# A change to a kernel

A Trainium2 kernel in raw Bass. Each change is traced through the code before it is run; then its result is given, and at the end why.

## The inputs

From the reference program:

~~~python
D_MODEL = 1024
BATCH = 1
SEQ = 512
DEPTH = 1
HEAD_DIM = 64
SB_HEADS = 8
SA_HEADS = 8
SA_KV_HEADS = 2
IDX_HEADS = 8
IDX_DIM = 32
TOPK_MAX = 256
Q_BLOCK = 128
D_FF = 4 * D_MODEL
EPS = 1e-6
SB_W = SB_HEADS * HEAD_DIM
SA_QW = SA_HEADS * HEAD_DIM
SA_KVW = SA_KV_HEADS * HEAD_DIM
IDX_QW = IDX_HEADS * IDX_DIM
SPLIT_SIZES = (SB_W, SB_W, SB_W, SA_QW, SA_KVW, SA_KVW, IDX_QW, IDX_DIM, IDX_HEADS, D_MODEL, D_MODEL)
PROJ_W = SB_W * 3 + SA_QW + 2 * SA_KVW + IDX_QW + IDX_DIM + IDX_HEADS + 2 * D_MODEL
kernel_name = "hybrid_stickbreak_dsa_gated_block"
_drawn_inputs = setup_inputs
def setup_inputs(seed: int = 0) -> dict:
    key = jax.random.key(seed)
    ks = jax.random.split(key, 16)
    L = DEPTH
    def nrm(k, shape, fan_in):
        return jax.random.normal(k, shape, jnp.float32) * (fan_in ** -0.5)
    def gain(k, shape):
        return 1.0 + 0.02 * jax.random.normal(k, shape, jnp.float32)
    return {
        "x": jax.random.normal(ks[0], (BATCH, SEQ, D_MODEL), jnp.float32),
        "norm_mix": gain(ks[1], (L, D_MODEL)),
        "w_in": nrm(ks[2], (L, D_MODEL, PROJ_W), D_MODEL),
        "q_norm_sb": gain(ks[3], (L, HEAD_DIM)),
        "k_norm_sb": gain(ks[4], (L, HEAD_DIM)),
        "q_norm_sa": gain(ks[5], (L, HEAD_DIM)),
        "k_norm_sa": gain(ks[6], (L, HEAD_DIM)),
        "w_branch_sb": nrm(ks[7], (L, SB_W, D_MODEL), SB_W),
        "w_branch_sa": nrm(ks[8], (L, SA_QW, D_MODEL), SA_QW),
        "w_out": nrm(ks[9], (L, D_MODEL, D_MODEL), D_MODEL),
        "norm_mlp": gain(ks[10], (L, D_MODEL)),
        "w_ff1": nrm(ks[11], (L, D_MODEL, D_FF), D_MODEL),
        "w_ff2": nrm(ks[12], (L, D_FF, D_MODEL), D_FF),
    }
def setup_inputs(seed=0):
    import zlib
    import numpy as np
    out = dict(_drawn_inputs(seed))
    spreads = {}
    factors = {'q_norm_sb': 8.0, 'k_norm_sb': 8.0, 'q_norm_sa': 8.0, 'k_norm_sa': 8.0, 'norm_mlp': 3.367}
    for name, (base, spread) in spreads.items():
        noise = np.random.default_rng([zlib.crc32(name.encode()), seed]).standard_normal(out[name].shape)
        drawn = base * np.exp(spread * noise) if base else spread * noise
        out[name] = __import__('jax').numpy.asarray(drawn.astype(out[name].dtype))
    for name, factor in factors.items():
        out[name] = (out[name] * factor).astype(out[name].dtype)
    return out
~~~

## The kernel

This version passes the check below. Parts that the changes do not touch are left out, as marked.

~~~python
from contextlib import ExitStack
import concourse.bass as bass
from concourse import mybir
ALU = mybir.AluOpType
ACT = mybir.ActivationFunctionType
AX = mybir.AxisListType
F32 = mybir.dt.float32
F32R = mybir.dt.float32r
I32 = mybir.dt.int32
BF16 = mybir.dt.bfloat16
P = 128
S = 512
D = 1024
FF = 4 * D
TB = S // P
KD = D // P
HD = 64
# ... lines 18 to 28 left out
RAW, CUT, SLAB = 4, 2, 2048
GROUPS = [C_KVI, C_QSB, C_KSB, C_QSA, C_VSB]
KVI, QSB, KSB, QSA, VSB = range(5)
SL_PROJ = 0
SL_GATE = SL_PROJ + 2 * len(GROUPS)
SL_BR = SL_GATE + 8
SL_OUT = SL_BR + 4
SL_FF = SL_OUT + 4
# ... lines 37 to 44 stand in the diff
def block_kernel(nc, x, norm_mix, w_in, q_norm_sb, k_norm_sb, q_norm_sa, k_norm_sa,
                 w_branch_sb, w_branch_sa, w_out, norm_mlp, w_ff1, w_ff2, out):
    ctx = ExitStack()
    with ctx:
        def sb(name, shape, dt, where=ctx):
            return where.enter_context(nc.sbuf_tensor(name, shape, dt))
        def sem(name):
            return ctx.enter_context(nc.semaphore(name))
# ... lines 53 to 117 left out
        xres = x_tok
        SQ = 8
        xn2 = [slot(8, 2), slot(10, 2)]
        hid = qo_sb[:, 0:4, :]
        hid_e, hid_o = hid[:, 0::2, :], hid[:, 1::2, :]
        h11, h21, h12, h22 = (t[:, :, a:a + 256] for t in (hid_e, hid_o) for a in (0, 256))
        sums = qo_sb[:, 4:8, :].rearrange("p q (j t) -> p q j t", j=2)
        sum_of = {S1: sums[:, 0], S2: sums[:, 1], S3: sums[:, 2], S4: sums[:, 3]}
        left = {A11: h11, A12: h12, A22: h22, **sum_of}
        left_hi, left_lo = (t[:, 0:7, :].rearrange("p q (j t) -> p q j t", j=2) for t in (a_hi, a_lo))
        raw_f, raw_w = [raw[:, (SL_FF + j) % RAW, :] for j in (0, 1)], [raw[:, (SL_FF + j) % RAW, :] for j in (2, 3)]
        b11, b12, b21, b22 = (r.rearrange("p (j n c) -> p n j c", j=2, n=2)[:, n] for r in raw_w for n in (0, 1))
        def pair(t):
            return t.rearrange("p (j c) -> p j c", j=2)
        t1, t2 = (pair(qT_sa[:, 2 * j:2 * j + 2, :].rearrange("p a b -> p (a b)")) for j in (0, 1))
        t3, t4 = pair(slot(10, 2)), t2
        right = {A11: b11, S2: t2, A12: b21, S1: t1, S4: b22, S3: t3, A22: t4}
        zsum = [slot(8), slot(9)]
        home3 = [(pair(cut3_hi[:, a:a + 1024]), pair(cut3_lo[:, a:a + 1024])) for a in (0, 1024)] + [
# ... lines 137 to 144 stand in the diff
        q_parts = [t[:, 0:2 * S].rearrange("p (a b) -> p a b", a=2) for t in (sp_hi, sp_lo)]
        k_parts = [slot(3).bitcast(F32R), slot(4).bitcast(F32R)]
        q_in, k_in = gates[:, 8:16, :], slot(5)
        kw_raw = lg[:, 0, 0:320].rearrange("p (k c) -> p k c", k=KD)
        mix_row = lg[0:1, 1, 0:D]
# ... lines 150 to 163 left out
        ps = ctx.enter_context(nc.psum_tensor("ps", [P, 8 * S], F32))
        def bank(j, a=0, b=S):
            return ps[:, j * S + a:j * S + b]
# ... lines 167 to 252 left out
        f1_done = sem("f1_done")
        f1_relu = sem("f1_relu")
        f1_sq = sem("f1_sq")
        s_made = sem("s_made")
        l_hi = sem("l_hi")
        l_lo = sem("l_lo")
        t_made = sem("t_made")
        r_hi = sem("r_hi")
        r_lo = sem("r_lo")
# ... lines 262 to 273 stand in the diff
        x_d = x[0]
        win, wsb, wsa, wout, wf1, wf2 = w_in[0], w_branch_sb[0], w_branch_sa[0], w_out[0], w_ff1[0], w_ff2[0]
        def slab_source(i):
            if i < SL_GATE:
# ... lines 278 to 281 left out
            if i < SL_OUT:
                q = i - SL_BR
                c0 = 512 * (q // 2)
                if q % 2 == 0:
                    return [(0, P, 4, rows(wsb, 0, 4, c0, 512))]
                return [(64 * g, 64, 4, wsa[256 * g:256 * g + 256, c0:c0 + 512].rearrange("(r d) c -> d r c", d=HD))
# ... lines 288 to 303 left out
        def ff_arrived(j, g):
            return raw_in[(SL_FF + j) % RAW], 16 * g + slab_arrived(SL_FF - RAW + j)[1] + 16
        def ff_slab(n, half):
            if isinstance(n, int) and n == 0 and half == 0:
# ... lines 308 to 314 stand in the diff
        def act_cut(i, part=0, parts=1):
            if part == 0:
                nc.scalar.wait_ge(*slab_arrived(i))
                if i >= CUT:
                    nc.scalar.wait_ge(*slab_used(i - CUT))
            w = SLAB // parts
            cut = nc.scalar.activation(cut_slot(i, cut_hi, part, parts), raw[:, i % RAW, part * w:(part + 1) * w], ACT.Copy)
            if part == parts - 1:
                cut.then_inc(hi_done, 1)
        def dve_cut(i, part=0, parts=1):
            nc.vector.wait_ge(hi_done, i + 1)
            w = SLAB // parts
            cut = nc.vector.tensor_tensor(cut_slot(i, cut_lo, part, parts), raw[:, i % RAW, part * w:(part + 1) * w],
                                          cut_slot(i, cut_hi, part, parts).bitcast(F32), ALU.subtract)
            if part == parts - 1:
# ... lines 330 to 350 left out
        def _(sp):
            def load(i):
                if i >= RAW:
                    sp.wait_ge(lo_done, i - RAW + 1)
                if i == RAW + 1:
                    sp.wait_ge(half_cut, 2)
                for p0, np_, nk, src in slab_source(i):
                    dst = raw[p0:p0 + np_, i % RAW, :].rearrange("p (k c) -> p k c", k=nk)
                    sp.dma_start(dst, src).then_inc(raw_in[i % RAW], 16)
            sp.dma_start(x_tok[:, 0, :], x_d[0:P, :]).then_inc(x_in[0], 16)
            def load_half(i, hf):
                dst = raw[:, i, :].rearrange("p (k c) -> p k c", k=4)
                sp.dma_start(dst[:, 2 * hf:2 * hf + 2, :], rows(win, 512 * i + 256 * hf, 2, GROUPS[KVI], 512)
                             ).then_inc(raw_in[i] if hf else half_in[i], 16)
            load_half(0, 0)
            sp.dma_start(x_tok[:, 1, :], x_d[P:2 * P, :]).then_inc(x_in[1], 16)
# ... lines 367 to 369 left out
            for m in range(2, TB):
                sp.dma_start(x_tok[:, m, :], x_d[m * P:(m + 1) * P, :]).then_inc(x_in[m], 16)
# ... lines 372 to 374 left out
            sp.dma_start(kw_raw, rows(win, 0, 8, C_KW, 40)).then_inc(kw_in, 16)
            for i in range(2, 6):
                load(i)
            sp.wait_ge(kix_out, 1)
            for quad in range(4):
                p = slice(IXD * quad, IXD * quad + IXD)
                sp.dma_start(k_in[p, :], k_parts[quad % 2][0:IXD, :].bitcast(F32)).then_inc(ix_stacked, 16)
            sp.wait_ge(tr_out, 4)
# ... lines 383 to 389 left out
            for m in range(TB):
                sp.wait_ge(mg_cut, 4 * (m // 2) + 4)
                if m == 2:
                    sp.dma_start(mlp_gain, norm_mlp.to_broadcast([P, D])).then_inc(mlp_gain_in, 16)
                sp.dma_start(xres[:, m, :], x_d[m * P:(m + 1) * P, :]).then_inc(x2_in[m], 16)
# ... lines 395 to 404 left out
            for half in range(2):
                sp.wait_ge(lo_done, SL_FF - RAW + half + 1)
                load_f(0, half)
            for half in range(2):
                sp.wait_ge(lo_done, SL_FF - 2 + half + 1)
                load_w(0, half)
            sp.wait_ge(f_lo, 1)
            load_f(1, 0)
            sp.wait_ge(f_lo, 2)
            load_f(1, 1)
            def load_round(g, f0=True, rest=True):
                if f0:
                    sp.wait_ge(f_lo, 2 * g + 3)
                    load_f(g + 2, 0)
                if rest:
                    sp.wait_ge(r_lo, 7 * g + 1)
                    load_w(g + 1, 0)
                    if f0:
                        sp.wait_ge(f_lo, 2 * g + 4)
                        load_f(g + 2, 1)
                    sp.wait_ge(r_lo, 7 * g + 5)
                    load_w(g + 1, 1)
            load_round(0)
# ... lines 428 to 435 stand in the diff
        def _(pool):
            count = [0]
            def link(ins):
                count[0] += 1
# ... lines 440 to 458 left out
            for m in range(TB):
                if m == 2:
                    pool.wait_ge(half_hi, 2)
                    pool.wait_ge(half_cut, 1)
                    pool.tensor_tensor(cut_slot(1, cut_lo, 0, 2), raw[:, 1, 0:SLAB // 2],
                                       cut_slot(1, cut_hi, 0, 2).bitcast(F32), ALU.subtract).then_inc(half_cut, 1)
# ... lines 465 to 489 left out
            for n in range(32):
                b, w = n // 8, (n // 8 + 1) * P
                bias = sa_bias[n % 4][:, 0:w]
                if n == 4:
                    for i in range(SL_GATE + 2, SL_GATE + 5):
                        pool.wait_ge(hi_done, i + 1)
                        pool.wait_ge(lo_done, i)
                        pool.tensor_tensor(cut_lo[:, i % CUT, :], raw[:, i % RAW, :], cut_hi[:, i % CUT, :].bitcast(F32),
                                           ALU.subtract).then_inc(lo_done, 1)
                if n >= 4:
                    pool.wait_ge(smax_done, n - 3)
                if n % 8 == 0:
# ... lines 502 to 504 left out
                    pool.tensor_tensor(bias, bias, topmask[b], ALU.add).then_inc(bias_done, 1)
# ... lines 506 to 509 left out
            for f in range(8):
                pool.wait_ge(br_out, 8 * (f // 4) + 4 + f % 4 + 1)
                pool.tensor_tensor(gates[:, f, :], gates[:, f, :], gates[:, 8 + f, :], ALU.add).then_inc(mg_sum, 1)
            for m in range(TB):
                rows_rsqrt(TB + m)
            def left_low(g, q):
                pool.wait_ge(l_hi, 7 * g + HI.index(q) + 1)
                return pool.tensor_tensor(left_lo[:, q], left[q], left_hi[:, q].bitcast(F32), ALU.subtract).then_inc(l_lo, 1)
            def left_parts(g, first=False):
                if not first:
                    pool.wait_ge(l_lo, 7 * g)
                    pool.wait_ge(s_made, 4 * g)
                pool.wait_ge(f1_sq, 4 * g + 4)
                pool.tensor_tensor(sum_of[S1], h21, h22, ALU.add).then_inc(s_made, 1)
                left_low(g, A11)
                pool.wait_ge(s_made, 4 * g + 1)
                pool.tensor_tensor(sum_of[S2], sum_of[S1], h11, ALU.subtract).then_inc(s_made, 1)
                left_low(g, S2)
                pool.tensor_tensor(sum_of[S3], h11, h21, ALU.subtract).then_inc(s_made, 1)
                pool.wait_ge(s_made, 4 * g + 2)
                pool.tensor_tensor(sum_of[S4], h12, sum_of[S2], ALU.subtract).then_inc(s_made, 1)
                for q in (A12, S1, S4, S3, A22):
                    left_low(g, q)
# ... lines 533 to 541 stand in the diff
            def norm_square(m, src, junk):
                A(junk, src, ACT.Square, accum_out=row_ss[:, m:m + 1]).then_inc(row_sq, 1)
            def norm_hi(u, dst):
                m, hf = divmod(u % 8, 2)
                act.wait_ge(nt_done, u + 1)
                A(dst[:, 4 * hf:4 * hf + 4, m * P:(m + 1) * P],
                  bank(4 + u % 2).rearrange("p (a b) -> p a b", a=4), ACT.Copy).then_inc(nt_hi, 1)
            def act_half(i):
# ... lines 550 to 554 left out
                A(cut_slot(i, cut_hi, 0, 2), raw[:, i, 0:SLAB // 2], ACT.Copy).then_inc(half_hi, 1)
# ... lines 556 to 578 left out
            A(gain[:, :], bank(7, 0, 4), ACT.Copy).then_inc(gain_ready, 1)
            act.wait_ge(gain_ready, 1)
            for j in (0, 2):
                A(gain[:, j:j + 1], gain[:, j:j + 1], ACT.Copy, scale=HD ** -0.5).then_inc(gain_ready, 1)
            act.wait_ge(kw_in, 16)
            A(kw_hi, kw_raw, ACT.Copy).then_inc(kw_hi_done, 1)
            def square(n):
                g, m = divmod(n, TB)
                act.wait_ge(proj_done, n + 1)
                if n >= 1:
                    act.wait_ge(ss_done, n)
                w = P if g == KVI else S
                A(slot(2)[:, 0:w], bank(m, 0, w), ACT.Square).then_inc(sq_done, 1)
            def turned(n):
# ... lines 593 to 595 left out
                if g == KVI:
                    A(k_sa[:, t], bank(b, 0, P), ACT.Copy, scale=gain[:, 3:4])
                    A(q_parts[0][:, :, t], bank(b, P, 3 * P).rearrange("p (a b) -> p a b", a=2),
                      ACT.Copy).then_inc(qix_hi, 1)
                else:
                    dst, gj = {QSB: (q_sb, 0), KSB: (kT_sb, 1), QSA: (qT_sa, 2)}[g]
                    A(dst[:, :, t], bank(b).rearrange("p (a b) -> p a b", a=4), ACT.Copy,
                      scale=gain[:, gj:gj + 1]).then_inc(tr_out, 1)
            def index_start():
# ... lines 605 to 608 left out
                A(q_stack[:, 0:4, :], q_in[:, 0:4, :], ACT.Copy).then_inc(ix_ready, 1)
# ... lines 610 to 688 left out
            for n in range(32 + 2):
# ... lines 690 to 694 left out
                if n >= 2:
# ... lines 696 to 702 left out
                    A(pT[u % 2][:, q % 2, 0:b + 1, q % 4 // 2, :],
                      bank(2 + q % 2, 0, (b + 1) * P).rearrange("p (a b) -> p a b", b=P), ACT.Copy).then_inc(pt_out, 1)
# ... lines 705 to 715 left out
            for c in range(8):
                if c == 4:
                    act.wait_ge(osa_out, 8)
                A(b_hi[:, c, :], (oT_sb if c < 4 else qT_sa)[:, c % 4, :], ACT.Copy).then_inc(o_hi, 1)
# ... lines 720 to 722 left out
            for q in range(4):
                if q < 4:
                    act_cut(SL_BR + 2 + q)
                if q % 2:
                    for j in range(4):
                        f = 4 * (q // 2) + j
                        act.wait_ge(mg_sum, f + 1)
                        A(a_hi[:, f, :], gates[:, f, :], ACT.Copy).then_inc(mg_hi, 1)
            act_cut(SL_OUT + 2)
            act_cut(SL_OUT + 3)
            def f_high(n, half):
                act.wait_ge(*ff_arrived(half, n))
                A(ff_slab(n, half)[0], raw_f[half], ACT.Copy).then_inc(f_hi, 1)
            def f_high_part(k):
                act.wait_ge(*ff_arrived(1, 0))
# ... lines 738 to 740 left out
            for m in range(TB):
# ... lines 742 to 746 left out
                norm_square(TB + m, xres[:, m, :], slot(14, 2))
# ... lines 748 to 754 left out
                return bank(2) if first and c == 2 else bank(6 + c % 2)
            def relu(n, c, first=False):
                act.wait_ge(f1_done, 4 * n + c + 1)
                if not first:
                    act.wait_ge(s_made, 4 * (n - 1) + (3 if c % 2 == 0 else 4))
# ... lines 760 to 773 stand in the diff
                if q in (A11, A12, S4):
                    act.wait_ge(*ff_arrived(2 if q == A11 else 3, g))
                else:
# ... lines 777 to 797 stand in the diff
            relu(0, 2, first=True)
# ... lines 799 to 805 stand in the diff
                right_high(g, A12, first)
                act.wait_ge(f1_done, 4 * g + 4)
                f_high(g + 1, 1)
                relu(g + 1, 0)
                for q in (S3, S4, A22):
# ... lines 811 to 818 stand in the diff
                f_high(g + 2, 0)
                right_high(g, S3)
                relu(g + 1, 2)
                right_high(g, A22)
                right_high(g + 1, A11)
# ... lines 824 to 846 stand in the diff
            count = [0]
            def link(ins):
                count[0] += 1
                ins.then_inc(dve_self, 1)
                dve.wait_ge(dve_self, count[0])
            V = nc.vector
# ... lines 853 to 859 left out
            link(V.tensor_tensor(below_f, ones_f, tri_f, ALU.subtract))
            V.tensor_copy(below_r, below_f).then_inc(const_cut, 1)
            def norm_scale(m, dst, src, g):
# ... lines 863 to 865 left out
            def norm_lo(u, hi, lo):
                m, hf = divmod(u % 8, 2)
                at = (slice(None), slice(4 * hf, 4 * hf + 4), slice(m * P, (m + 1) * P))
                dve.wait_ge(nt_hi, u + 1)
                V.tensor_tensor(lo[at], bank(4 + u % 2).rearrange("p (a b) -> p a b", a=4), hi[at].bitcast(F32),
                                ALU.subtract).then_inc(nt_cut, 1)
            def dve_half(i):
                dve.wait_ge(half_hi, i + 1)
                V.tensor_tensor(cut_slot(i, cut_lo, 0, 2), raw[:, i, 0:SLAB // 2], cut_slot(i, cut_hi, 0, 2).bitcast(F32),
                                ALU.subtract).then_inc(half_cut, 1)
# ... lines 876 to 891 left out
            V.tensor_tensor(kw_lo, kw_raw, kw_hi.bitcast(F32), ALU.subtract).then_inc(kw_cut, 1)
# ... lines 893 to 906 left out
            def head_sums(n):
# ... lines 908 to 912 left out
                V.tensor_reduce(head_ss[:, n % 2, 0:nh], slot(2)[:, 0:nh * HD].rearrange("p (h d) -> p h d", d=HD),
                                AX.X, ALU.add).then_inc(ss_done, 1)
# ... lines 915 to 933 left out
            def index_scores(part, cut=None):
                for u in range(4 * part, 4 * part + 4):
                    b, h = u // 8 + 1, u % 8
                    dve.wait_ge(relu_done, u + 1)
                    src, wgt = rel[u % 2][:, 0:(b + 1) * P], w_tok[:, b, h:h + 1]
# ... lines 939 to 1068 left out
            for c in range(8):
                dve.wait_ge(o_hi, c + 1)
                V.tensor_tensor(b_lo[:, c, :], (oT_sb if c < 4 else qT_sa)[:, c % 4, :],
                                b_hi[:, c, :].bitcast(F32), ALU.subtract).then_inc(o_cut, 1)
            dve_cut(SL_BR + 1)
            for q in range(4):
# ... lines 1075 to 1080 left out
                if q % 2:
                    for j in range(4):
                        f = 4 * (q // 2) + j
                        dve.wait_ge(mg_hi, f + 1)
                        V.tensor_tensor(a_lo[:, f, :], gates[:, f, :], a_hi[:, f, :].bitcast(F32),
                                        ALU.subtract).then_inc(mg_cut, 1)
            def add_to_x(n, m):
                part = xres[:, m, n * 512:(n + 1) * 512]
# ... lines 1089 to 1095 left out
            def f_low(n, half):
                dve.wait_ge(f_hi, 2 * n + half + 1)
                hi, lo = ff_slab(n, half)
                V.tensor_tensor(lo, raw_f[half], hi.bitcast(F32), ALU.subtract).then_inc(f_lo, 1)
# ... lines 1100 to 1118 left out
            def f_low_part(k):
                hi, lo = ff_slab(0, 1)
                w = slice(k * 1024, (k + 1) * 1024)
                return V.tensor_tensor(lo[:, w], raw_f[1][:, w], hi[:, w].bitcast(F32), ALU.subtract)
# ... lines 1123 to 1128 left out
            second_lo(3)
            def ff1_bank(c, first):
                return bank(2) if first and c == 2 else bank(6 + c % 2)
            def square(n, c, first=False):
                dve.wait_ge(f1_relu, 4 * n + c + 1)
# ... lines 1134 to 1148 stand in the diff
                if not first:
                    dve.wait_ge(r_lo, 7 * (g - 1) + 7)
                dve.wait_ge(t_made, 4 * g + 1)
                V.tensor_tensor(t2, b22, t1, ALU.subtract).then_inc(t_made, 1)
            def t4_made(g):
                dve.wait_ge(t_made, 4 * g + 3)
# ... lines 1155 to 1170 stand in the diff
                            add = V.tensor_copy(zsum[t], src)
                        else:
                            add = V.tensor_tensor(zsum[t], src, zsum[t], ALU.add)
# ... lines 1174 to 1184 stand in the diff
            square(0, 1)
            t1_t3(0, first=True)
            t2_made(0, first=True)
            f_low(1, 0)
            square(0, 2, first=True)
            right_low(0, A11)
            square(0, 3)
            def dve_round(g, first=False):
                right_low(g, S2)
                right_low(g, A12)
                square(g + 1, 0)
                drain(g, A11, first)
                drain(g, S2, first)
                right_low(g, S1)
                t4_made(g)
                f_low(g + 1, 1)
                right_low(g, S4)
                square(g + 1, 1)
                drain(g, A12, first)
                right_low(g, S3)
                drain(g, S1, first)
            def dve_round_end(g, first=False):
                f_low(g + 2, 0)
                t1_t3(g + 1)
                square(g + 1, 2)
                drain(g, S4, first)
                right_low(g, A22)
                drain(g, S3, first)
                t2_made(g + 1)
# ... lines 1214 to 1252 stand in the diff
            def norm_turn(m, src):
                pe.wait_ge(row_scaled, m + 1)
                for hf in range(2):
                    u = 2 * m + hf
                    if u >= 2:
                        pe.wait_ge(nt_cut, u - 1)
                    for k in range(4):
                        t = T.transpose(bank(4 + u % 2, k * P, (k + 1) * P),
                                        src[:, (4 * hf + k) * P:(4 * hf + k + 1) * P], ident[:, :])
                    t.then_inc(nt_done, 1)
            def keep_warm(n):
                for _ in range(n):
                    T.matmul(bank(3), ident_b, cold_b[:, :], start=True, stop=True)
            pe.wait_ge(one_row_made, 1)
            pe.wait_ge(mix_row_in, 16)
            for hf in range(2):
                mm = T.matmul(bank(6 + hf), one_row, mix_row[:, hf * S:(hf + 1) * S], start=True, stop=True)
            mm.then_inc(mix_spread, 1)
# ... lines 1271 to 1275 left out
            def project_part(g, half, m, between=None, first=False):
                for k in range(4):
# ... lines 1278 to 1287 left out
                    mm = moving_weights(SL_PROJ + 2 * g + half, k, bank(proj_bank(g, m)), a_hi[:, kk, t], a_lo[:, kk, t],
# ... lines 1289 to 1292 left out
            def project(g, half, index=False):
# ... lines 1294 to 1297 left out
                for m in range(3 if g == VSB and half else TB):
# ... lines 1299 to 1306 left out
                    mm = project_part(g, half, m, (lambda k: index_logits(u0 + k)) if index and u0 >= 0 else None)
                    if half == 1:
                        mm.then_inc(proj_done, 1)
                    elif m == TB - 1:
                        mm.then_inc(half_done, 1)
# ... lines 1312 to 1337 left out
            for k in range(KD):
                T.matmul(bank(6)[0:104, :], kw_both[:, k, :], a_hi[:, k, :], start=(k == 0), stop=(k == KD - 1),
                         skip_group_check=True)
                mm = T.matmul(bank(6)[0:40, :], kw_hi[:, k, :], a_lo[:, k, :], start=False, stop=(k == KD - 1),
                              skip_group_check=True)
# ... lines 1343 to 1363 left out
            def logits(c):
# ... lines 1365 to 1371 left out
                for h in (2 * c, 2 * c + 1):
                    for i in range(4):
                        mm = T.matmul(zt(h, i)[:, 0:P], ident_b, mask_b, start=False, stop=False, skip_group_check=True)
                    mm.then_inc(z_done, 1)
            def sum_later(h):
                pe.wait_ge(sp_done, h + 1)
                for i in range(4):
                    for j in range(i, min(i + 2, 4)):
                        a, last = ZCOL[j], j == min(i + 1, 3)
                        if j == 3:
                            mm = T.matmul(zt(h, i, j), tri_f if i == j else below_f, lg[:, h % 2, a:a + P],
# ... lines 1383 to 1390 left out
            def weighted_values(c):
# ... lines 1392 to 1396 left out
                for i in range(4):
                    for h in (2 * c, 2 * c + 1):
                        p0 = 64 * (h % 2)
                        mm = T.matmul(bank(6, i * P, S)[p0:p0 + 64, :], v_sb[:, i, h * HD:(h + 1) * HD],
                                      weights[h % 2][:, ZCOL[i]:ZCOL[i] + (4 - i) * P], start=(i == 0), stop=(i == 3),
                                      skip_group_check=True)
                mm.then_inc(av_done, 1)
            def gate(f, k0=0, k1=KD):
# ... lines 1405 to 1415 left out
                for k in range(k0, k1):
                    mm = stationary_weights(i, k, KD, (f % 2) * P, bank(gate_bank(f)), a_hi[:, k, :], a_lo[:, k, :],
# ... lines 1418 to 1457 left out
            def sa_values(u):
# ... lines 1459 to 1462 left out
                for i in range(b + 1):
                    for g in range(SAKV):
                        mm = T.matmul(bank(4 + u % 2, 0, 2 * P)[64 * g:64 * g + 64, :], v_sa[:, i, 64 * g:64 * g + 64],
# ... lines 1466 to 1484 left out
            for q in range(4):
                i = SL_BR + q
                slab_ready(i)
                for j in range(4):
# ... lines 1489 to 1492 left out
                    for k in range(4):
# ... lines 1494 to 1496 left out
                        mm = stationary_weights(i, k, 4, j * P, bank(4 * (q % 2) + j), b_hi[:, c, :], b_lo[:, c, :],
                                                start=(k == 0), stop=(k == 3))
                    mm.then_inc(br_done, 1)
            def out_part(n, half, m):
                for k in range(4):
# ... lines 1502 to 1504 left out
                    mm = moving_weights(SL_OUT + 2 * n + half, k, bank(m), a_hi[:, kk, t], a_lo[:, kk, t],
# ... lines 1506 to 1509 left out
            for m in range(TB):
                mm = out_part(0, 0, m)
            mm.then_inc(half_done, 1)
# ... lines 1513 to 1526 left out
            def ff1_part(n, c, a, b, into=None):
                w_hi, w_lo = ff_slab(n, c // 2)
                dst = bank(6 + c % 2 if into is None else into, a, b)
                for k in range(KD):
                    w = slice(256 * k + (c % 2) * P, 256 * k + (c % 2) * P + P)
                    T.matmul(dst, w_hi[:, w], b_hi[:, k, a:b], start=(k == 0), stop=False)
                    T.matmul(dst, w_hi[:, w], b_lo[:, k, a:b], start=False, stop=False)
                    mm = T.matmul(dst, w_lo[:, w], b_hi[:, k, a:b], start=False, stop=(k == KD - 1))
                return mm
            def ff1(n, c, a=0):
                if c % 2 == 0:
                    pe.wait_ge(f_lo, 2 * n + c // 2 + 1)
                pe.wait_ge(f1_sq, 4 * n + c - 1)
# ... lines 1540 to 1561 stand in the diff
            ff1_part(0, 1, 0, 256)
            norm_turn(TB + 3, xn2[1])
            pe.wait_ge(f_lo, 2)
            pe.wait_ge(wo_out, 7)
            ff1_part(0, 2, 0, 256, into=2)
            pe.wait_ge(nt_cut, 16)
            ff1_part(0, 0, 256, S).then_inc(f1_done, 1)
            ff1_part(0, 1, 256, S).then_inc(f1_done, 1)
            ff1_part(0, 2, 256, S, into=2).then_inc(f1_done, 1)
            ff1(0, 3)
            pe.wait_ge(wo_out, 8)
            def pe_round(g, first=False):
                ff1(g + 1, 0)
                product(g, A11, first)
                product(g, S2, first)
                ff1(g + 1, 1)
                product(g, A12, first)
                product(g, S1, first)
                ff1(g + 1, 2)
                product(g, S4, first)
                product(g, S3, first)
# ... lines 1583 to 1612 stand in the diff
def kernel(**inputs):
    import numpy as _np
    import concourse.bacc as _bacc
    from concourse import mybir as _mybir
    from concourse.bass_utils import run_bass_kernel_spmd as _run
# ... lines 1618 to 1623 left out
    for i, (shape, dtype) in enumerate(_OUTS):
# ... lines 1625 to 1630 left out
~~~

## The check

Each version is built for the chip and then run in the instruction-level simulator with its race detector on. The run must end, and the outputs must be finite and agree with the reference within bounds. A version can fail by a data race, a semaphore race, a deadlock, NaN or inf, wrong values, a read of memory that it has not written, or a refusal by the build. The simulator fills memory that was never written with NaN and refuses most reads of bytes that still belong to an earlier tile. The race detector takes semaphore waits and drains, with what follows from them, as order. Queue order serves between TensorE's matmuls and transposes, except in the row-tile case below; on another engine it does not order a compute instruction's write after an earlier compute instruction's read, whatever the distance. It also counts as data races, when nothing orders them, two engines on one PSUM bank and 32-partition quadrant, reads included; two matmuls from different row tiles of one tiling mode into one bank and quadrant; and two Pool instructions in which different Q7 cores both read or both write the same 16 partitions, the cores being counted from each operand's start partition. A wait on an engine's compute instruction covers its earlier compute instructions. Most reads of SBUF or PSUM bytes last written under another tensor's name are refused, padding included.

## Change 1, to the kernel above

~~~diff
--- before.py
+++ after.py
@@ -37,8 +37,14 @@
 FG = 8
 A11, S2, A12, S1, S4, S3, A22 = range(7)
 HI = [A11, A12, S1, S2, S3, S4, A22]
-LAST_BANK = [0, 1, 4, 5, 6, 7, 2, 3, 0]
-OUT_PARTS = [(u % TB, 512 * (u // TB), 512 * (u // TB) + 512) for u in range(7)] + [(3, 512, 768), (3, 768, 1024)]
+PE_TURN = {FG - 2: [A11, S2, A12, S1, S3, S4, A22], FG - 1: [A11, S2, S1, A12, S3, S4, A22]}
+LEFT_TURN = {FG - 1: [A11, A12, S2, S1, S3, S4, A22]}
+RIGHT_TURN = {FG - 1: PE_TURN[FG - 1]}
+def place(turns, g, q):
+    return turns[g].index(q) if isinstance(g, int) and g in turns else q
+OUT_PARTS = [(A12, 0, 0), (A12, 1, 0), (S3, 0, 0), (S3, 1, 0), (S4, 0, 0), (S4, 1, 0), (A22, 0, 0),
+             (A22, 1, 0), (A22, 1, 1)]
+PART = {A12: (0, 0), S1: (2, 1), S4: (0, 1), S3: (2, 1), A22: (2, 0)}
 ZCOL = [0, 512, 1024, 896]
 ZW = 1280
 WARM = (4, 3)
@@ -137,8 +143,10 @@
             (pair(home_hi[:, :]), pair(home_lo[:, :]))]
         home4 = [(pair(cut_hi[:, s, a:a + 1024]), pair(cut_lo[:, s, a:a + 1024])) for s in range(2) for a in (0, 1024)]
         home = [home3[j] for j in (1, 2, 0, 1, 2, 0, 2)]
-        last_right = [b11, b21, b12, b22]
-        home_last = [home4[0], home4[1], home3[1], home3[0]]
+        late_home = {(FG - 2, A22): home4[0], (FG - 1, A11): home4[1], (FG - 1, S2): home3[1], (FG - 1, S1): home4[2],
+                     (FG - 1, A12): home4[3], (FG - 1, S3): home3[0], (FG - 1, S4): home3[2], (FG - 1, A22): home4[0]}
+        def home_at(g, q):
+            return late_home[g, q] if isinstance(g, int) and (g, q) in late_home else home[q]
         tok = [slot(0), slot(1)]
         kw_sb = slot(6)
         lg_flat = lg[:, :, :].rearrange("p a b -> p (a b)")
@@ -262,12 +270,6 @@
         prod_done = sem("prod_done")
         drained = sem("drained")
         z_added = sem("z_added")
-        hid_hi = sem("hid_hi")
-        hid_lo = sem("hid_lo")
-        last_hi = sem("last_hi")
-        last_lo = sem("last_lo")
-        last_done = sem("last_done")
-        x_final = sem("x_final")
         y_out = sem("y_out")
         def rows(w, r0, nk, c0, nc_):
             return w[r0:r0 + nk * P, c0:c0 + nc_].rearrange("(k p) c -> p k c", p=P)
@@ -308,7 +310,7 @@
                 return cut3_hi[:, :], cut3_lo[:, :]
             return cut_hi[:, half, :], cut_lo[:, half, :]
         def prod_end(g, q):
-            return 14 * g + 2 * q + 2
+            return 14 * g + 2 * place(PE_TURN, g, q) + 2
         def cut_slot(i, part, k, nk):
             w = SLAB // nk
             return part[:, i % CUT, k * w:(k + 1) * w]
@@ -428,8 +430,10 @@
             with sp.Fori(1, FG - 2) as g:
                 load_round(g)
             load_round(FG - 2, f0=False)
-            for v, (m, c0, c1) in enumerate(OUT_PARTS):
-                sp.wait_ge(x_final, v + 1)
+            for q, t, hf in OUT_PARTS:
+                m, c0 = PART[q][0] + t, 512 * PART[q][1] + 256 * hf
+                c1 = c0 + (256 if (q, t) == (A22, 1) else 512)
+                sp.wait_ge(drained, prod_end(FG - 1, q) - 1 + t + hf)
                 sp.dma_start(out[0, m * P:(m + 1) * P, c0:c1], xres[:, m, c0:c1]).then_inc(y_out, 16)
             sp.wait_ge(y_out, 16 * len(OUT_PARTS))
         @block.gpsimd
@@ -533,9 +537,24 @@
             left_parts(0, first=True)
             with pool.Fori(1, FG - 1) as g:
                 left_parts(g)
-            for c in range(4):
-                pool.wait_ge(hid_hi, c + 1)
-                pool.tensor_tensor(left_lo[:, c], pair(hid[:, c, :]), left_hi[:, c].bitcast(F32), ALU.subtract).then_inc(hid_lo, 1)
+            def left_parts_last(g):
+                pool.wait_ge(l_lo, 7 * g)
+                pool.wait_ge(s_made, 4 * g)
+                pool.wait_ge(f1_sq, 4 * g + 3)
+                left_low(g, A11)
+                pool.tensor_tensor(sum_of[S3], h11, h21, ALU.subtract).then_inc(s_made, 1)
+                pool.wait_ge(f1_sq, 4 * g + 4)
+                pool.tensor_tensor(sum_of[S1], h21, h22, ALU.add).then_inc(s_made, 1)
+                pool.wait_ge(s_made, 4 * g + 2)
+                pool.tensor_tensor(sum_of[S2], sum_of[S1], h11, ALU.subtract).then_inc(s_made, 1)
+                left_low(g, A12)
+                left_low(g, S2)
+                left_low(g, S1)
+                pool.wait_ge(s_made, 4 * g + 3)
+                pool.tensor_tensor(sum_of[S4], h12, sum_of[S2], ALU.subtract).then_inc(s_made, 1)
+                for q in (S3, S4, A22):
+                    left_low(g, q)
+            left_parts_last(FG - 1)
         @block.scalar
         def _(act):
             A = nc.scalar.activation
@@ -760,14 +779,16 @@
                     act.wait_ge(l_lo, 7 * (n - 1) + (1 if c % 2 == 0 else 7))
                 A(hid[:, c, :], ff1_bank(c, first), ACT.Relu).then_inc(f1_relu, 1)
             def left_high(n, q, first=False):
+                last = isinstance(n, int) and n == FG - 1
                 if q in (A11, A12, A22):
-                    act.wait_ge(f1_sq, 4 * n + 4)
+                    act.wait_ge(f1_sq, 4 * n + (3 if last and q == A11 else 4))
                 else:
-                    act.wait_ge(s_made, 4 * n + q_made[q])
+                    act.wait_ge(s_made, 4 * n + (last_made if last else q_made)[q])
                 if not first:
                     act.wait_ge(prod_done, prod_end(n - 1, q))
                 A(left_hi[:, q], left[q], ACT.Copy).then_inc(l_hi, 1)
             q_made = {S1: 1, S2: 2, S3: 3, S4: 4}
+            last_made = {S3: 1, S1: 2, S2: 3, S4: 4}
             t_turn = {S1: 1, S3: 2, S2: 3, A22: 4}
             home_of = {A11: (-1, S1), S2: (-1, A22), A12: (-1, S3), S1: (0, A11), S4: (0, S2), S3: (0, A12), A22: (0, S4)}
             def right_high(g, q, first=False):
@@ -777,21 +798,16 @@
                     act.wait_ge(t_made, 4 * g + t_turn[q])
                 if first and q in (A11, A12):
                     act.wait_ge(f1_done, 2)
+                elif isinstance(g, int) and (g, q) in ((FG - 2, A22), (FG - 1, A11)):
+                    act.wait_ge(f1_done, 4 * (FG - 1) + 2)
+                elif isinstance(g, int) and (g, q) in ((FG - 1, S1), (FG - 1, A12)):
+                    act.wait_ge(f1_done, 4 * (FG - 1) + 4)
+                elif isinstance(g, int) and g == FG - 1:
+                    act.wait_ge(prod_done, prod_end(FG - 2, {S2: S1, S3: S3, S4: S4, A22: A22}[q]))
                 elif not (first and q == S2):
                     back, user = home_of[q]
                     act.wait_ge(prod_done, prod_end(g + back, user))
-                A(home[q][0], right[q], ACT.Copy).then_inc(r_hi, 1)
-            def hidden_high(c):
-                act.wait_ge(f1_sq, 4 * (FG - 1) + c + 1)
-                act.wait_ge(prod_done, prod_end(FG - 2, c))
-                A(left_hi[:, c], pair(hid[:, c, :]), ACT.Copy).then_inc(hid_hi, 1)
-            def last_high(u):
-                act.wait_ge(*ff_arrived(2 + u % 2, FG - 1))
-                if u < 2:
-                    act.wait_ge(f1_done, 4 * (FG - 1) + 2)
-                else:
-                    act.wait_ge(prod_done, prod_end(FG - 2, (S1, S3)[u - 2]))
-                A(home_last[u][0], last_right[u], ACT.Copy).then_inc(last_hi, 1)
+                A(home_at(g, q)[0], right[q], ACT.Copy).then_inc(r_hi, 1)
             relu(0, 0, first=True)
             relu(0, 1, first=True)
             f_high(1, 0)
@@ -799,7 +815,7 @@
             right_high(0, A11, first=True)
             relu(0, 3, first=True)
             left_high(0, A11, first=True)
-            def act_round(g, first=False, final=False):
+            def act_round(g, first=False):
                 right_high(g, S2, first)
                 for q in (A12, S1, S2):
                     left_high(g, q, first)
@@ -811,8 +827,6 @@
                     left_high(g, q, first)
                 right_high(g, S1)
                 right_high(g, S4)
-                if final:
-                    hidden_high(0)
                 relu(g + 1, 1)
             def act_round_end(g):
                 act.wait_ge(f1_done, 4 * (g + 1) + 2)
@@ -824,23 +838,29 @@
                 relu(g + 1, 3)
                 left_high(g + 1, A11)
             def act_last_end(g):
-                last_high(0)
-                hidden_high(1)
                 right_high(g, S3)
+                right_high(g, A22)
+                right_high(g + 1, A11)
                 relu(g + 1, 2)
-                last_high(1)
-                last_high(2)
-                hidden_high(2)
-                right_high(g, A22)
-                last_high(3)
+                left_high(g + 1, A11)
+                right_high(g + 1, S2)
                 relu(g + 1, 3)
-                hidden_high(3)
+                right_high(g + 1, S1)
+                for q in (A12, S1, S2):
+                    left_high(g + 1, q)
+                right_high(g + 1, A12)
+                left_high(g + 1, S3)
+                right_high(g + 1, S3)
+                right_high(g + 1, S4)
+                left_high(g + 1, S4)
+                left_high(g + 1, A22)
+                right_high(g + 1, A22)
             act_round(0, first=True)
             act_round_end(0)
             with act.Fori(1, FG - 2) as g:
                 act_round(g)
                 act_round_end(g)
-            act_round(FG - 2, final=True)
+            act_round(FG - 2)
             act_last_end(FG - 2)
         @block.vector
         def _(dve):
@@ -1134,15 +1154,19 @@
                 V.scalar_tensor_tensor(out=hid[:, c, :], in0=ff1_bank(c, first), scalar=0.0, in1=hid[:, c, :],
                                        op0=ALU.max, op1=ALU.mult).then_inc(f1_sq, 1)
             def right_low(g, q):
-                dve.wait_ge(r_hi, 7 * g + q + 1)
-                hi, lo = home[q]
+                dve.wait_ge(r_hi, 7 * g + place(RIGHT_TURN, g, q) + 1)
+                hi, lo = home_at(g, q)
                 V.tensor_tensor(lo, right[q], hi.bitcast(F32), ALU.subtract).then_inc(r_lo, 1)
-            def t1_t3(g, first=False):
+            def t1_made(g, first=False):
                 if not first:
                     dve.wait_ge(r_lo, 7 * (g - 1) + 6)
                     dve.wait_ge(t_made, 4 * (g - 1) + 4)
                 dve.wait_ge(*ff_arrived(2, g))
                 V.tensor_tensor(t1, b12, b11, ALU.subtract).then_inc(t_made, 1)
+            def t1_t3(g, first=False):
+                t1_made(g, first)
+                t3_made(g)
+            def t3_made(g):
                 dve.wait_ge(*ff_arrived(3, g))
                 V.tensor_tensor(t3, b22, b12, ALU.subtract).then_inc(t_made, 1)
             def t2_made(g, first=False):
@@ -1155,16 +1179,16 @@
                 dve.wait_ge(r_lo, 7 * g + 2)
                 V.tensor_tensor(t4, b21, t2, ALU.subtract).then_inc(t_made, 1)
             BANK = {A11: 0, A12: 0, S2: 2, S3: 2, A22: 2, S1: 4, S4: 4}
-            PART = {A12: (0, 0), S1: (2, 1), S4: (0, 1), S3: (2, 1), A22: (2, 0)}
             WROTE = {A11: (-1, S2), S2: (0, A11), A12: (-1, A12), S1: (-1, S3), S4: (-1, S4), S3: (0, S1), A22: (-1, A22)}
+            Z_TURN = [S1, S4, A22]
             def drain(g, q, first=False, last=False):
                 back, wrote = WROTE[q]
                 for t in range(2):
                     dve.wait_ge(prod_done, prod_end(g, q) - 1 + t)
-                    if last and q == A22:
-                        dve.wait_ge(z_added, 4 + t + 1)
+                    if last and q in Z_TURN:
+                        dve.wait_ge(z_added, 2 * Z_TURN.index(q) + t + 1)
                     elif not (first and back):
-                        dve.wait_ge(drained, 14 * (g + back) + 2 * wrote + t + 1)
+                        dve.wait_ge(drained, prod_end(g + back, wrote) - 1 + t)
                     src = bank(BANK[q] + t)
                     if q in (A11, S2):
                         if first and q == A11:
@@ -1174,11 +1198,21 @@
                     else:
                         m, n = PART[q]
                         part = xres[:, m + t, n * 512:(n + 1) * 512]
+                        if last and q == S3 and t == 1:
+                            dve.wait_ge(z_added, 6)
+                            half = xres[:, 3, 256:512]
+                            V.tensor_tensor(half, src[:, 256:512], half, ALU.add)
+                        if last and q == A22 and t == 1:
+                            V.tensor_tensor(part[:, 0:256], src[:, 0:256], part[:, 0:256], ALU.add).then_inc(drained, 1)
+                            dve.wait_ge(prod_done, prod_end(g, q) + 1)
+                            dve.wait_ge(drained, prod_end(g, S3))
+                            src, part = bank(6, 256, 512), part[:, 256:512]
                         add = V.tensor_tensor(part, src, part, ALU.add)
                     add.then_inc(drained, 1)
-            def add_z(m, n, drains):
+            def add_z(q):
+                m, n = PART[q]
                 for t in range(2):
-                    dve.wait_ge(drained, drains + t + 1)
+                    dve.wait_ge(drained, prod_end(FG - 1, S2) - 1 + t)
                     part = xres[:, m + t, n * 512:(n + 1) * 512]
                     V.tensor_tensor(part, part, zsum[t], ALU.add).then_inc(z_added, 1)
             square(0, 0)
@@ -1214,39 +1248,56 @@
                 right_low(g + 1, A11)
                 square(g + 1, 3)
                 drain(g, A22, first)
-            def last_low(u):
-                dve.wait_ge(last_hi, u + 1)
-                hi, lo = home_last[u]
-                V.tensor_tensor(lo, last_right[u], hi.bitcast(F32), ALU.subtract).then_inc(last_lo, 1)
-            def dve_last_end(g):
-                last_low(0)
+            def dve_late(g):
+                right_low(g, S2)
+                right_low(g, A12)
+                f_low(g + 1, 1)
+                square(g + 1, 0)
+                drain(g, A11)
+                drain(g, S2)
+                right_low(g, S1)
+                t4_made(g)
+                right_low(g, S4)
+                square(g + 1, 1)
+                drain(g, A12)
+                right_low(g, S3)
+                right_low(g, A22)
+                t1_made(g + 1)
+                right_low(g + 1, A11)
                 square(g + 1, 2)
-                last_low(1)
+                t3_made(g + 1)
+                t2_made(g + 1)
+                drain(g, S1)
+                right_low(g + 1, S2)
+                square(g + 1, 3)
+                drain(g, S3)
+                right_low(g + 1, S1)
                 drain(g, S4)
-                last_low(2)
+                right_low(g + 1, A12)
+                t4_made(g + 1)
+                right_low(g + 1, S3)
+                drain(g, A22)
+                right_low(g + 1, S4)
+            def dve_last(g):
+                drain(g, A11)
                 right_low(g, A22)
-                drain(g, S3)
-                add_z(0, 1, 14 * g + 2 * S4)
-                last_low(3)
-                add_z(2, 1, 14 * g + 2 * S3)
-                add_z(2, 0, 14 * g + 2 * S3)
-                square(g + 1, 3)
+                drain(g, S2)
+                add_z(S1)
+                drain(g, S1, last=True)
+                add_z(S4)
+                drain(g, A12)
+                add_z(A22)
+                drain(g, S3, last=True)
+                drain(g, S4, last=True)
                 drain(g, A22, last=True)
-                for v, (m, c0, c1) in enumerate(OUT_PARTS):
-                    part = xres[:, m, c0:c1]
-                    src = bank(LAST_BANK[v], c0 % 512, c0 % 512 + c1 - c0)
-                    dve.wait_ge(last_done, v + 1)
-                    dve.wait_ge(drained, 14 * g + 14)
-                    dve.wait_ge(z_added, 6)
-                    V.tensor_tensor(part, src, part, ALU.add).then_inc(x_final, 1)
             dve.wait_ge(wo_out, 8)
             dve_round(0, first=True)
             dve_round_end(0, first=True)
             with dve.Fori(1, FG - 2) as g:
                 dve_round(g)
                 dve_round_end(g)
-            dve_round(FG - 2)
-            dve_last_end(FG - 2)
+            dve_late(FG - 2)
+            dve_last(FG - 1)
         @block.tensor
         def _(pe):
             T = nc.tensor
@@ -1540,22 +1591,23 @@
                 ff1_part(n, c, a, S).then_inc(f1_done, 1)
             BANK = {A11: 0, A12: 0, S2: 2, S3: 2, A22: 2, S1: 4, S4: 4}
             BEFORE = {A11: (-1, A12), S2: (-1, A22), S1: (-1, S4), A12: (0, A11), S4: (0, S1), S3: (0, S2), A22: (0, S3)}
-            def product(g, q, first=False):
-                hi, lo = home[q]
-                pe.wait_ge(r_lo, 7 * g + q + 1)
-                pe.wait_ge(l_lo, 7 * g + q + 1)
+            def product(g, q, first=False, halves=False):
+                hi, lo = home_at(g, q)
+                pe.wait_ge(r_lo, 7 * g + place(RIGHT_TURN, g, q) + 1)
+                pe.wait_ge(l_lo, 7 * g + place(LEFT_TURN, g, q) + 1)
                 opens = q in (A11, S2, S1, S3)
                 back, before = BEFORE[q]
                 for t in range(2):
                     if not (first and back):
-                        pe.wait_ge(drained, 14 * (g + back) + 2 * before + t + 1)
-                    for j in range(2):
-                        l_h, l_l = (part[:, q, j, t * P:(t + 1) * P] for part in (left_hi, left_lo))
-                        dst = bank(BANK[q] + t)
-                        T.matmul(dst, l_h, hi[:, j, :], start=opens and j == 0, stop=False, skip_group_check=True)
-                        T.matmul(dst, l_h, lo[:, j, :], start=False, stop=False, skip_group_check=True)
-                        mm = T.matmul(dst, l_l, hi[:, j, :], start=False, stop=(j == 1), skip_group_check=True)
-                    mm.then_inc(prod_done, 1)
+                        pe.wait_ge(drained, prod_end(g + back, before) - 1 + t)
+                    for a, b in ((0, 256), (256, S)) if halves and t else ((0, S),):
+                        for j in range(2):
+                            l_h, l_l = (part[:, q, j, t * P:(t + 1) * P] for part in (left_hi, left_lo))
+                            dst = bank(6 if a else BANK[q] + t, a, b)
+                            T.matmul(dst, l_h, hi[:, j, a:b], start=(opens or a > 0) and j == 0, stop=False, skip_group_check=True)
+                            T.matmul(dst, l_h, lo[:, j, a:b], start=False, stop=False, skip_group_check=True)
+                            mm = T.matmul(dst, l_l, hi[:, j, a:b], start=False, stop=(j == 1), skip_group_check=True)
+                        mm.then_inc(prod_done, 1)
             pe.wait_ge(f_lo, 1)
             pe.wait_ge(nt_cut, 12)
             ff1_part(0, 0, 0, 256)
@@ -1583,30 +1635,21 @@
                 ff1(g + 1, 3)
                 product(g, A22, first)
             pe_round(0, first=True)
-            with pe.Fori(1, FG - 1) as g:
+            with pe.Fori(1, FG - 2) as g:
                 pe_round(g)
-            held = 14 * (FG - 2)
-            for v, (m, c0, c1) in enumerate(OUT_PARTS):
-                u, n = v, c0 // 512
-                a, b = c0 % 512, c0 % 512 + c1 - c0
-                dst = bank(LAST_BANK[u], a, b)
-                if u in (4, 5):
-                    pe.wait_ge(f1_sq, 4 * (FG - 1) + u - 1)
-                elif u == 8:
-                    pe.wait_ge(x_final, 1)
-                else:
-                    pe.wait_ge(drained, held + 2 * {0: A12, 2: A22, 4: S4}[LAST_BANK[u] // 2 * 2] + u % 2 + 1)
-                for c in range(4):
-                    if u == 0:
-                        pe.wait_ge(hid_lo, c + 1)
-                    if c < 2:
-                        pe.wait_ge(last_lo, 2 * n + c + 1)
-                    l_h, l_l = (part[:, c, m // 2, m % 2 * P:m % 2 * P + P] for part in (left_hi, left_lo))
-                    hi, lo = (w[:, c // 2, a:b] for w in home_last[2 * n + c % 2])
-                    T.matmul(dst, l_h, hi, start=(c == 0), stop=False)
-                    T.matmul(dst, l_h, lo, start=False, stop=False)
-                    mm = T.matmul(dst, l_l, hi, start=False, stop=(c == 3))
-                mm.then_inc(last_done, 1)
+            g = FG - 2
+            ff1(g + 1, 0)
+            product(g, A11)
+            product(g, S2)
+            ff1(g + 1, 1)
+            product(g, A12)
+            ff1(g + 1, 2)
+            product(g, S1)
+            ff1(g + 1, 3)
+            for q in (S3, S4, A22):
+                product(g, q)
+            for q in PE_TURN[g + 1]:
+                product(g + 1, q, halves=(q == A22))
 _INS = ["x", "norm_mix", "w_in", "q_norm_sb", "k_norm_sb", "q_norm_sa", "k_norm_sa",
         "w_branch_sb", "w_branch_sa", "w_out", "norm_mlp", "w_ff1", "w_ff2"]
 _OUTS = [((1, S, D), "float32")]
~~~

### Trace

1. The diff in order.
 - Tables: `PE_TURN`, `LEFT_TURN`, `RIGHT_TURN`, `place`; new `OUT_PARTS`; `PART` becomes global.
 - `late_home`/`home_at`: weight pieces of rounds 6 and 7 in cut3, home and cut slots.
 - Six semaphores of the old last round go.
 - `prod_end` follows `PE_TURN`.
 - SP: stores wait on `drained`.
 - Pool: `left_parts_last(7)`.
 - ACT: `left_high`, `right_high`, `act_last_end`.
 - DVE: `right_low`, split `t1_t3`, `drain`, `add_z`, `dve_late(6)`, `dve_last(7)`.
 - PE: `product` with `halves`; loop to 5, rounds 6 and 7 unrolled.

2. Do the counts agree across engines? FG = 8. Round 6 products run A11, S2, A12, S1, S3, S4, A22; `dve_late` drains in that same order, so `prod_end(6, S3)` = 84+8+2 = 94 and S4 is 96 for both `prod_done` and `drained`. Round 7 runs A11, S2, S1, A12, S3, S4, A22 on PE, and `dve_last` drains the same. In the loops `g` is no int, so `place` returns `q`, the old order.

3. `r_lo`: round 6 has A11 (in `dve_round_end(5)`), S2, A12, S1, S4, S3, A22, which is the index order. Round 7 in ACT: A11, S2, S1, A12, S3, S4, A22; in DVE the same; `RIGHT_TURN[7]` the same. `product(7, A12)` waits 49+3+1 = 53, the fourth. `l_lo`: Pool goes A11, A12, S2, S1, S3, S4, A22, equal to `LEFT_TURN[7]`. Pool's `l_hi` wait uses `HI` = A11, A12, S1, S2, S3, S4, A22; ACT issues exactly that. Consistent.

4. Does Pool read unfinished hidden values? A11 and S3 start at `f1_sq` 31, that is squares c = 0, 1, 2. The unpacking order `for t in (hid_e, hid_o) for a in (0, 256)` makes h11 and h21 both from `hid_e`, chunks 0 and 2. So S3 = h11 − h21 needs no chunk 3. S1 uses h22 (chunks 1, 3) after 32. `s_made` goes S3 29, S1 30, S2 31, S4 32; `last_made` matches, and S2 and S4 wait 30 and 31 before reading sums. Old sums are protected by `l_lo` 49 and `s_made` 28.

5. Are the weight homes free? Normal homes: A11 and S1 in home3[1], A12 and S3 in home3[0], S2, S4, A22 in home3[2].
 - (6, A22) to home4[0] and (7, A11) to home4[1], both cut slot 0: wait `f1_done` 30, after `ff1(7,1)`, the last reader of slot 0.
 - (7, S1), (7, A12) to home4[2], home4[3], slot 1: wait `f1_done` 32.
 - (7, S2) to home3[1]: waits product (6, S1). (7, S3) to home3[0]: waits (6, S3). (7, S4) to home3[2]: waits (6, S4), and (6, A22) is no longer there. (7, A22) to home4[0]: waits (6, A22).
 The low half is written after `r_hi`, which carries the same waits. No f slab of round 8 is loaded.

6. Temporaries. `t1_made(7)` waits `r_lo` 48 (S3 of round 6), covering S1's read of t1 and S3's read of t3, so the later `t3_made(7)` is also ordered. `t2_made(7)` waits 49, covering A22's read of t4, the same bytes. `t4_made(7)` waits `t_made` 31 and `r_lo` 51, the second right_low of round 7, S2. SP's `load_w(7, ·)` waits 43 and 47; every read of b21 and b22 in round 6 (t2, A12, t4, S4) precedes the fifth. Ordered.

7. Could rounds 6 and 7 deadlock? PE: ff1(7,0), A11, S2, ff1(7,1), A12, ff1(7,2), S1, ff1(7,3). `ff1(7,2)` wants `f_lo` 16 and `f1_sq` 29; `dve_late` puts `f_low(7,1)` and `square(7,0)` before any drain, and ACT's `f_high(7,1)` and `relu(7,0)` need only `f1_done` 28 and 29 and round 6 left pieces. `ff1(7,3)` wants `square(7,1)`, which waits on `relu(7,1)`, behind `right_high(6, S4)`, which of the products needs only S2. `right_high(6, S3)` wants A12, before S1 on PE. `square(7,2)` needs `relu(7,2)`, behind `right_high(7, A11)` with slab 0 free. `right_high(7, S2)` needs `left_high(7, A11)` (`f1_sq` 31, already given), t2 (given earlier on DVE) and product S1. `square(7,3)` needs `relu(7,3)`, `f1_done` 32, free of later drains.

8. Continuing: `right_low(7, A12)` sits behind `left_high` A12, S1, S2, which need `f1_sq` 32 and Pool sums 30 and 31; Pool's S1 and S2 need only A11's `l_hi` and squares. `right_low(7, S3)` needs product (6, S3), which needs the drain of (6, S2). `drain(6, A22)` needs S3 drained, issued before. `right_low(7, S4)` needs product (6, S4), which needs the drain of S1, earlier on DVE. `right_high(7, A22)` follows product (6, A22); DVE reads it in `dve_last` after `drain(7, A11)`, whose inputs came earlier. No cycle.

9. PSUM. Bank 4: `product(7, S1)` waits the drain of (6, S4); S4 accumulates after S1 drained. Bank 2: S2, S3, A22 each wait the preceding drain. Bank 0: A12 after A11. The split A22 for t = 1 puts columns 256–511 in bank 6 with start true. By the Trainium skill's PSUM page first_mm clears the whole 2 KiB bank's bits, harmless since bank 6's earlier ff1 results were consumed: `l_lo` 56 follows `f1_sq` 32. The lower half accumulates on S3 in bank 3, whose bits S3 set.

10. Is S3 lost for those upper columns? `drain(7, S3)` at t = 1 adds `src[:, 256:512]` into `xres[:, 3, 256:512]` after `z_added` 6; the following `add` increments `drained` to 108, so PE cannot touch bank 3 before both reads end, since the Trainium skill makes VectorE strict FIFO and the check lets a wait cover earlier instructions. Counting: A22 gives `prod_done` 111, 112, 113. DVE waits 112, adds 0:256 (`drained` 112), waits 113 and `drained` 108, then adds bank 6. Bank 3 is read only after its group ended.

11. Sums: `add_z` order S1, S4, A22 gives `z_added` 1–6, matching `Z_TURN`; each waits `drained` 102−1+t = 101+t, the final zsum, which also covers round 6's writes to that part. `drain` S3 waits S1's drain on the shared part. A12 gets no z, as before.

12. Stores: A12 waits 105 and 106, S3 107 and 108, S4 109 and 110, A22 111, 112 and 113, each the last write to its part. The nine parts cover rows 0–3 by both halves. The t = 1 halves are disjoint from the add in flight.

13. Leftovers: every use of `LAST_BANK`, `hid_hi`, `last_*`, `x_final` in the printed code is deleted; `final=` has no caller left. Lines left out hold no printed clue of another use.

14. Weighing: the riskiest new access is the bank 6 half with its side add of S3, closed by `dve.wait_ge(drained, prod_end(g, S3))` and `prod_end(g, q) + 1`. The last round now uses the seven-product scheme as the others do, a slight rounding change. The forecast is a pass.

Verdict before the run: it passes the check (chance of passing: 88 in 100).

### Result

The version passed the check. It also gave the right result on a Trainium2 chip.

## Why change 1 passed

A near version failed with a data race:

~~~text
PsumBankConflict: PSUM bank conflict (core 0): DVE READ(ps) and the earlier PE WRITE(ps) both use PSUM bank 3, partitions 0-31, and nothing orders them: the earlier instruction is PE instruction #3288 and engine DVE is only synchronized with PE instructions through #3282.
Prior Instruction I-6106 :  PE Matmult out=[dt.float32@ps_set+1792:[[4096, 128], [1, 256]]] in=[dt.float32r@cut_hi_set+768:[[4096, 128], [1, 256]], dt.float32r@a_lo_set+3456:[[4096, 128], [1, 128]]] start_tensor_calc=False stop_tensor_calc=True tile_size=(128, 128) tile_position=(0, 0)  update:S[prod_done]++1
[cut]
~~~

From that version to this one:

~~~diff
--- before.py
+++ after.py
@@ -1199,8 +1199,13 @@
                         m, n = PART[q]
                         part = xres[:, m + t, n * 512:(n + 1) * 512]
+                        if last and q == S3 and t == 1:
+                            dve.wait_ge(z_added, 6)
+                            half = xres[:, 3, 256:512]
+                            V.tensor_tensor(half, src[:, 256:512], half, ALU.add)
                         if last and q == A22 and t == 1:
                             V.tensor_tensor(part[:, 0:256], src[:, 0:256], part[:, 0:256], ALU.add).then_inc(drained, 1)
                             dve.wait_ge(prod_done, prod_end(g, q) + 1)
-                            src, part = src[:, 256:512], part[:, 256:512]
+                            dve.wait_ge(drained, prod_end(g, S3))
+                            src, part = bank(6, 256, 512), part[:, 256:512]
                         add = V.tensor_tensor(part, src, part, ALU.add)
                     add.then_inc(drained, 1)
@@ -1283,5 +1288,5 @@
                 drain(g, A12)
                 add_z(A22)
-                drain(g, S3)
+                drain(g, S3, last=True)
                 drain(g, S4, last=True)
                 drain(g, A22, last=True)
@@ -1599,6 +1604,6 @@
                         for j in range(2):
                             l_h, l_l = (part[:, q, j, t * P:(t + 1) * P] for part in (left_hi, left_lo))
-                            dst = bank(BANK[q] + t, a, b)
-                            T.matmul(dst, l_h, hi[:, j, a:b], start=opens and j == 0, stop=False, skip_group_check=True)
+                            dst = bank(6 if a else BANK[q] + t, a, b)
+                            T.matmul(dst, l_h, hi[:, j, a:b], start=(opens or a > 0) and j == 0, stop=False, skip_group_check=True)
                             T.matmul(dst, l_h, lo[:, j, a:b], start=False, stop=False, skip_group_check=True)
                             mm = T.matmul(dst, l_l, hi[:, j, a:b], start=False, stop=(j == 1), skip_group_check=True)
~~~

The weak point is the split last product, `halves=(q == A22)`. While PE computes the upper columns for t = 1, DVE already adds `src[:, 0:256]` out of bank 3, released by `prod_done` 112.

In the near version the upper columns stayed in bank 3. The message's PE write at ps+1792 is 3·512 + 256, with `stop_tensor_calc=True`. PE #3288 lies six matmuls after #3282, exactly one half, so DVE was ordered only behind the lower half. Disjoint columns do not help: the PSUM page and the message count a conflict by bank and quadrant.

`dst = bank(6 if a else BANK[q] + t, a, b)` moves the write to another bank. `start=(opens or a > 0) and j == 0` opens a fresh group there, so S3's partial sum in bank 3 is no longer included. `drain(g, S3, last=True)` adds it separately into `xres[:, 3, 256:512]`, after `z_added` 6. DVE then waits `prod_done` 113 and `drained` 108 before adding bank 6. `ff1` is finished with bank 6: product A22 waits `l_lo` 56, which follows `f1_sq` 32.

The trace in hindsight. The forecast was right. Steps 9 and 10 decided it: upper half in bank 6, S3's columns added separately, `prod_done` 111 to 113. They tested the values and the bank's earlier use, but never said that DVE reads bank 3 while PE writes the other half, the conflict the move removes.

Step 6 is false in "precedes the fifth": S4's `right_low` is itself the fifth (`r_lo` 47), and t3 also reads b22. Step 7's "need only f1_done 28 and 29 and round 6 left pieces" omits `ff_arrived(1, 7)`, which `f_high(7, 1)` waits on. Neither alters the verdict.

Step 13 rested on left-out lines. The pass settles its doubt about deleted names, and the deadlock question of steps 7 and 8.

To carry over. When a matmul's output is split by columns so that VectorE can drain the first part early, check that the two parts lie in different PSUM banks (or quadrants), and that a part moved out of an accumulating bank still receives the sum left behind.
